# Two-layer adaptive-norm transformer with five attention branches, gated merge and MLP

A Trainium2 kernel in raw Bass, and a series of changes to it. Each change is traced through the code, then its result is given.

The SP queue streams weight chunks into `w_raw`, ACT rounds each into `w_hi`, GPSIMD forms the remainder `w_lo`, and PE accumulates three products per block in banks of `ps`, which has eight. Each of the two layers normalises, projects, runs five attention branches, merges them through sigmoid gates, applies an output projection and ends with an MLP taken in four quarters. In `norm`, DVE's `times` writes `n_b`, ACT applies scale and bias into `n_a` and the high half of `dst`, and DVE subtracts to get the low half. SBUF buffers stand at hand-set offsets, and many of them share bytes at different times. Counting semaphores such as `normed`, `modded`, `h_ready`, `w_used` and `bank_free` order the engines within a stage, and drained barriers separate the stages.

## The inputs

The reference program's inputs, by name, type and shape:

~~~text
x: float32 [1, 512, 1024]
c: float32 [1, 1024]
ctx: float32 [1, 256, 1024]
c_ctx: float32 [1024]
w_ada: float32 [2, 1024, 6144]
b_ada: float32 [2, 6144]
g_norm1: float32 [2, 1024]
g_norm2: float32 [2, 1024]
w_in: float32 [2, 1024, 6496]
g_mla_qa: float32 [2, 192]
w_mla_uq: float32 [2, 192, 384]
g_mla_kva: float32 [2, 128]
w_mla_ukv: float32 [2, 128, 512]
g_mla_q: float32 [2, 96]
g_mla_k: float32 [2, 96]
g_na_q: float32 [2, 64]
g_na_k: float32 [2, 64]
na_rpb: float32 [2, 4, 15, 31]
g_diff_q: float32 [2, 32]
g_diff_k: float32 [2, 32]
diff_lq1: float32 [2, 32]
diff_lk1: float32 [2, 32]
diff_lq2: float32 [2, 32]
diff_lk2: float32 [2, 32]
g_diff_sub: float32 [2, 64]
g_gqa_q: float32 [2, 64]
g_gqa_k: float32 [2, 64]
w_branch: float32 [2, 4, 256, 1024]
w_out: float32 [2, 1024, 1024]
w_up: float32 [2, 1024, 4096]
w_down: float32 [2, 4096, 1024]
~~~

## The kernel

This version passes the check below. Parts that the changes do not touch are left out, as marked.

~~~python
import math
from contextlib import ExitStack
import numpy as np
import concourse.bass as bass
from concourse import mybir
D, DEPTH, S, C = 1024, 2, 512, 256
T = S + C
P = 128
KT = D // P
GW, GR = 64, S // 64
HD, NH = 64, 4
QL, KVL, RD, NOPE, QK = 192, 128, 32, 64, 96
DD = 32
EPS = 1e-6
NEG = -1.0e30
GQA_ORDER = (0, 2, 1, 3)
NT, NTL = T // P, S // P
ZG = 480
NKVG, NQG = 3, 2
ZC = ZG * (NKVG + NQG)
CQ, NAQ, DQ, GQ, CKV, KR, NAK, NAV, DK, DV, GK, GV = np.cumsum(
    [0, 192, 256, 256, 256, 128, 32, 256, 256, 256, 256, 128]).tolist()
MLO = NAK
NZ, NP4, NO, NM = 20, 32, 8, 64
NCH = NZ + NP4 + NO + NM
SLOTS = 4
WMAX = 10 * P
ADA0 = 16
ADAN = 48
# ... lines 30 to 35 left out
SM = _o
def na_tiles(i):
    return list(range(max(i - 1, 0), min(i + 2, NTL)))
NA_KIND = [0, 1, 1, 2]
NA_TAB = [(0, 256), (256, 384), (640, 256)]
NA_SRC = [128, 0, 0]
def program(nc, a, out):
    f32, f32r = mybir.dt.float32, mybir.dt.float32r
    ALU, ACT, AX = mybir.AluOpType, mybir.ActivationFunctionType, mybir.AxisListType
    ctx = ExitStack()
    with ctx:
        sem = lambda name: ctx.enter_context(nc.semaphore(name))
        persistent = lambda name, shape, dt=f32: ctx.enter_context(nc.sbuf_tensor(name, shape, dt))
# ... lines 49 to 73 left out
        KB = 1024
        Z_END = NT * ZC * 4
        F1 = Z_END
        Y0 = F1 + 2 * KT * T * 4
        A0 = (nc.sbuf_usable_end - (Y0 + 25 * KB)) // 64 * 64
        assert nc.sbuf_base <= A0
        at = lambda name, off, shape, dt=f32: nc.alloc_sbuf_tensor_at(name, shape, dt, offset=A0 + off)
        z = at("z", 0, [P, NT, ZC])
        act0 = at("act0", 0, [P, 2, KT, T], f32r)
        act1 = at("act1", F1, [P, 2, KT, T], f32r)
        ada_init = at("ada_init", 0, [P, ADA0, KT * P])
        ada_acc0 = at("ada_acc0", Y0 + 6 * KB, [P, 2, KT * P])
        sig = at("sig", 48 * KB, [P, 2, T])
        y_sb = at("y_sb", Y0, [P, KT, T])
        n_a = at("n_a", Y0, [P, 2, T])
        n_b = at("n_b", Y0 + 6 * KB, [P, 2, T])
        r_sb = at("r_sb", Y0, [P, 2, T])
        q_sb = at("q_sb", Y0 + 6 * KB, [P, 2, T])
        tmp_z = [at("tmp_z0", Y0, [P, NT, 256]), at("tmp_z1", Y0 + 6 * KB, [P, NT, 256])]
        ss_z = at("ss_z", Y0 + 12 * KB, [P, 256])
        ukv_sb = at("ukv_sb", Y0 + 13 * KB, [P, 512])
        uq_sb = at("uq_sb", Y0 + 15 * KB, [P, 2, 384])
        rope_sb = at("rope_sb", Y0 + 18 * KB, [P, NTL, 192])
        small = at("small", Y0 + 21 * KB, [P, SM])
        A_ = F1
        cT = at("cT", A_ + 9 * KB, [P, 3, T])
        mlaq = at("mlaq", A_ + 24 * KB, [P, NT, 384])
        mlak = at("mlak", A_ + 33 * KB, [P, NT, 384])
        mlav = at("mlav", A_ + 42 * KB, [P, NT, 256])
        QT = at("QT", A_, [P, 2, T])
        KTr = at("KTr", A_ + 6 * KB, [P, 4, T])
# ... lines 105 to 112 left out
        ps = ctx.enter_context(nc.psum_tensor("ps", [P, 8, 512], f32))
# ... lines 114 to 161 left out
        PREP = [("cq", CQ, 1, 192, "qa", True, 0, 0), ("naq", NAQ, 4, 64, "nq", True, 0, 0),
# ... lines 163 to 165 left out
        NB = 2
# ... lines 167 to 177 left out
        BR = ("na", "diff0", "diff1", "gqa", "mla")
        HEADS = {"na": range(NH), "diff0": (0, 1), "diff1": (2, 3), "gqa": range(NH), "mla": range(NH)}
        PIECES = {"up": 3, "na": 4, "diff0": 3, "diff1": 3, "gqa": 4, "mla": 8}
        is_diff = lambda b: b.startswith("diff")
        TILE_ORDER = ((0, 4, 1, 5, 2, 3), (0, 1, 2, 3))
# ... lines 183 to 185 left out
        def unit_base(l, b):
            u = m = 0
            for k in range(DEPTH):
                for c in BR:
                    if (k, c) == (l, b):
                        return u, m
                    u += len(units[k][c])
                    m += len(units[k][c]) * nmaps[c]
        def piece_base(l, b, parity=None):
            count = lambda c: PIECES[c] if parity is None else (PIECES[c] + 1 - parity) // 2
            order = ("up",) + BR
            return (sum(count(c) for c in order) * l + sum(count(c) for c in order[:order.index(b)]))
        def key_tiles(b, t):
            if t >= NTL:
                return list(range(NTL, NT))
            return (na_tiles(t) if b == "na" else list(range(NTL))) + list(range(NTL, NT))
        def branch_view(b):
            return {"na": ((z, NAQ), (z, NAK), (z, NAV)), "diff0": ((z, DQ), (z, DK), (z, DV)),
                    "diff1": ((z, DQ + 128), (z, DK + 128), (z, DV)),
                    "gqa": ((z, GQ), (z, GK), (z, GV)), "mla": ((mlaq, 0), (mlak, 0), (mlav, 0))}[b]
        def up_pieces(l):
            return [(z, col, w, n, [(cT[0:w, i, :], None)]) for i, (col, w, n) in
                    enumerate(((CQ, P, ntq(l)), (CQ + P, 64, ntq(l)), (CKV, P, NT)))]
        def pieces(l, b):
            (qs, q0), (ks, k0), _ = branch_view(b)
            if b == "mla":
                return ([(qs, q0 + 96 * h, 96, ntq(l), [(QTm[0:96, h, :], None)]) for h in range(4)]
                        + [(ks, k0 + 96 * h, 96, NT, [(KTm[0:96, h, :], None)]) for h in range(4)])
            nq = 1 if is_diff(b) else 2
            per, m0 = (4, 2) if is_diff(b) else (2, 0)
            parts = {"na": ((0, (0, 1)), (1, (0, 1))), "gqa": ((0, (0,)), (0, (1,)))}.get(b, ((0, (0, 1)), (0, (2, 3))))
            return ([(qs, q0 + 128 * j, 128, ntq(l), [(QT[:, j, :], None)]) for j in range(nq)]
                    + [(ks, k0 + 128 * j, 128, NT, [(KTr[:, per * j + i, :], row_mask[:, m0 + i:m0 + i + 1])
                                                    for i in kept]) for j, kept in parts])
        def o_dest(b, h, t):
            if b == "gqa":
                h = GQA_ORDER[h]
            c0 = {"na": NAQ, "diff0": DQ, "diff1": DQ, "gqa": GQ, "mla": MLO}[b] + 64 * h
            return z[:, t, c0:c0 + 64]
        def qk_operands(b, h, mp, t):
            q = slice(t * P, t * P + P)
            if b == "mla":
                return QTm[0:96, h, q], KTm[0:96, h, :]
            if is_diff(b):
                return QT[:, 0, q], KTr[:, (h % 2) * 2 + mp, :]
            if b == "na":
                return QT[:, h // 2, q], KTr[:, h, :]
            return QT[:, h // 2, q], KTr[:, h % 2, :]
        def v_slice(b, h, kt):
            (vs, v0) = branch_view(b)[2]
            hv = h % 2 if b == "gqa" else h
            return vs[:, kt, v0 + 64 * hv:v0 + 64 * hv + 64]
        S_BANK = [0, 2]
        PT_BANK, O_BANK = 4, 6
        ZBANKS = 6
        NSTEP = NP4 + NO + NM
# ... lines 242 to 245 left out
        ADA_STEPS = (1, 3, 5, 9, 11, 13)
        LAST_PHASE = 1 + 4 * DEPTH
        n_up = lambda l: up_base(l) + len(up_list(l))
        ROOT_UNIT = (18, 13)
# ... lines 250 to 252 left out
        PH = {"pe": pe_phase, "act": act_phase, "dve": dve_phase}
        def barrier(eng, me):
            eng.drain().then_inc(PH[me], 1)
            phase[me] += 1
            for other in PH:
                if other != me:
                    eng.wait_ge(PH[other], phase[me])
        CH0 = lambda l: l * NCH
        def scale_rows(e, link, src, c0, heads, d, nt, ss, g):
            v = src[:, 0:nt, c0:c0 + heads * d].rearrange("p t (h d) -> p t h d", d=d)
            link(e.tensor_tensor(v, v, ss.unsqueeze(3).to_broadcast([P, nt, heads, d]), ALU.mult))
            o, w = GO[g]
            gb = small[:, o:o + w].unsqueeze(1).unsqueeze(1).to_broadcast([P, nt, heads, d])
            link(e.tensor_tensor(v, v, gb, ALU.mult))
# ... lines 267 to 279 left out
        def _(sp):
            for dst, src in ((c_sb, a["cT"]), (b_sb, a["b_ada"]), (gn_sb, a["gn"]), (ident, a["ident"])):
                sp.dma_start(dst[:], src).then_inc(const_in, 16)
            for j in (2, 0, 3, 1):
                if j == 1:
                    sp.dma_start(x_sb[:], a["xT"]).then_inc(x_in, 16)
                n = ADA0 // 4
                sp.dma_start(ada_init[:, j * n:(j + 1) * n, :],
                             a["w_ada"][j * n:(j + 1) * n].rearrange("j p n -> p j n")).then_inc(ada_first[j], 16)
            def load(c, src, width, k):
                if not isinstance(c, int) or c >= 2:
                    sp.wait_ge(w_ready, c - 1)
                sp.dma_start(w_raw[:, k, 0:width], src).then_inc(w_in[k], 16)
            for l in range(DEPTH):
# ... lines 294 to 307 left out
            sp.wait_ge(dve_phase, LAST_PHASE)
            sp.dma_start(out, x_sb[:, :, 0:S]).then_inc(out_done, 16)
            sp.wait_ge(out_done, 16)
        @block.gpsimd
        def _(pool):
            chain = [0]
            def link(ins):
                chain[0] += 1
                ins.then_inc(pool_step, 1)
                pool.wait_ge(pool_step, chain[0])
            def sums(src, c0, heads, d, nt, tmp, ss):
                v, w = src[:, 0:nt, c0:c0 + heads * d], tmp[:, 0:nt, 0:heads * d]
                link(nc.gpsimd.tensor_tensor(w, v, v, ALU.mult))
                w = w.rearrange("p t (h d) -> p t h d", d=d)
                ss = ss if len(ss.shape) == 3 else ss.rearrange("p (t h) -> p t h", h=heads)
                n = d
                while n % 2 == 0:
                    n = n // 2
                    link(nc.gpsimd.tensor_tensor(w[:, :, :, 0:n], w[:, :, :, 0:n], w[:, :, :, n:2 * n], ALU.add))
                for i in range(1, n):
                    link(nc.gpsimd.tensor_tensor(w[:, :, :, 0:1], w[:, :, :, 0:1], w[:, :, :, i:i + 1], ALU.add))
                link(nc.gpsimd.tensor_scalar(ss, w[:, :, :, 0], 1.0 / d, EPS, ALU.mult, ALU.add))
            def low(c, width, k):
                pool.wait_ge(w_rounded, c + 1)
                nc.gpsimd.tensor_tensor(w_lo[:, k, 0:width], w_raw[:, k % 2, 0:width],
                                        w_hi[:, k, 0:width].bitcast(f32), ALU.subtract).then_inc(w_ready, 1)
            for l in range(DEPTH):
                c0 = CH0(l)
# ... lines 336 to 374 left out
        def residual(l, part, m, sg, p):
            for i, (t0, tn) in enumerate(sg):
                ins = nc.vector.scalar_tensor_tensor(
                    x_sb[:, m, t0:t0 + tn], ps[:, 3 * p + 2 * i, 0:tn], mod[:, l, part * KT + m, i:i + 1],
                    x_sb[:, m, t0:t0 + tn], ALU.mult, ALU.add)
            ins.then_inc(bank_free, 1)
        @block.scalar
        def _(act):
            chain = [0]
            def link(ins):
                chain[0] += 1
                ins.then_inc(act_step, 1)
                act.wait_ge(act_step, chain[0])
            def high(c, width, k, first=False):
                act.wait_ge(w_in[k % 2], (c // 2) * 16 + 16 if isinstance(c, int) else c * 8 + (16 - 8 * (k % 2)))
                if not first:
                    act.wait_ge(w_used, c - 3)
                nc.scalar.activation(w_hi[:, k, 0:width], w_raw[:, k % 2, 0:width], ACT.Copy).then_inc(w_rounded, 1)
            def square(f, kt, tt):
                if kt >= 3:
                    act.wait_ge(sq_added, stat_base(f)[1] + kt - 2)
                nc.scalar.activation(n_a[:, kt % 2, 0:tt] if kt else rstd[:, 0:tt], x_sb[:, kt, 0:tt],
                                     ACT.Square).then_inc(sq_ready, 1)
            def roots_of_sums(f, sg):
                act.wait_ge(ssq_done, f + 1)
                for i, (t0, tn) in enumerate(sg):
                    nc.scalar.activation(rstd[:, t0:t0 + tn], ps[:, i, 0:tn], ACT.Sqrt, bias=eps_sb[:, 0:1],
                                         scale=1.0 / D).then_inc(std_ready, 1)
            def norm(l, which, dst, sg):
                n = norm_no["act"]
                for kt in range(KT):
                    act.wait_ge(normed, n * KT + kt + 1)
                    if kt >= 2:
                        act.wait_ge(h_ready, n * KT + kt - 1)
                    for v, (t0, tn) in enumerate(sg):
                        ins = nc.scalar.activation(n_a[:, kt % 2, t0:t0 + tn], n_b[:, kt % 2, t0:t0 + tn], ACT.Identity,
                                                   bias=mod[:, l, (3 * which) * KT + kt, v:v + 1],
                                                   scale=nscale[:, l, which, kt, v:v + 1])
                        if v < len(sg) - 1:
                            continue
                        link(ins)
                    tt = sg[-1][0] + sg[-1][1]
                    nc.scalar.activation(dst[:, 0, kt, 0:tt], n_a[:, kt % 2, 0:tt], ACT.Copy).then_inc(modded, 1)
                norm_no["act"] += 1
            act.wait_ge(const_in, 16 * 4)
            nc.scalar.activation(csig[:], c_sb[:], ACT.Sigmoid).then_inc(c_sig, 1)
            act.wait_ge(x_in, 16)
            for kt in range(KT):
                square(0, kt, T)
            roots_of_sums(0, both)
            for c in range(SLOTS):
                high(c, 2 * ZG, c, first=True)
            barrier(act, "act")
            for l in range(DEPTH):
                sg, c0 = segs(l), CH0(l)
                for dst, src in ((small, a["small"][l:l + 1, :].to_broadcast([P, SM])), (rope_sb, a["rope"]),
                                 (uq_sb, a["uq"][l]), (ukv_sb, a["ukv"][l])):
                    act.dma_start(dst[:], src).then_inc(late_in, 16)
                if l:
                    roots_of_sums(2 * l, both)
                norm(l, 0, act1, both)
                def roots(k):
                    act.wait_ge(ss_ready, l * NB + k + 1)
                    for p in (p for p in PREP if p[7] == k):
                        s0 = ss_off[p[0]]
                        s1 = s0 + (ntq(l) if p[5] else NT) * p[2]
                        ins = nc.scalar.activation(ss_z[:, s0:s1], ss_z[:, s0:s1], ACT.Sqrt)
                    ins.then_inc(rt_ready, 1)
                for g in range(5):
                    n = zt(l, g)
                    for tt in range(n):
                        if tt == 2 and g in (2, 4):
                            roots(g // 2 - 1)
                        if tt == n - 2:
                            for i in range(4 if g < 4 else 2):
                                cc = 4 * g + 4 + i
                                high(c0 + cc, 2 * ZG if cc < NZ else WMAX, cc % SLOTS)
                        k = zbase(l, g) + tt
                        act.wait_ge(z_prod, k + 1)
                        nc.scalar.activation(z[:, tt, g * ZG:(g + 1) * ZG], ps[:, k % ZBANKS, 0:ZG],
                                             ACT.Copy).then_inc(z_copied, 1)
                act.wait_ge(lam_s, l + 1)
                nc.scalar.activation(lam_t[:, 2:4], lam_t[:, 0:2], ACT.Exp).then_inc(lam_e, 1)
                def copy_pieces(todo, base):
                    for i, (src, col, w, n, dsts) in enumerate(todo):
                        if i % 2 == 0:
                            continue
                        act.wait_ge(piece_t, base + i + 1)
                        piece = flat[0:w, S_BANK[1] * 512:S_BANK[1] * 512 + n * P]
                        for dst, keep in dsts:
                            ins = nc.scalar.activation(dst[:, 0:n * P], piece, ACT.Copy,
                                                       scale=1.0 if keep is None else keep)
                        ins.then_inc(piece_a, 1)
# ... lines 468 to 474 left out
                for b in BR:
                    ub, mb = unit_base(l, b)
                    us = units[l][b]
                    def exps(u):
# ... lines 479 to 482 left out
                        for mp in range(nmaps[b]):
# ... lines 484 to 488 left out
                            W = P * len(kts)
                            if b == "na" and t < NTL:
                                L = W - C
# ... lines 492 to 498 left out
                    def pt_copy(u):
                        W = P * len(key_tiles(b, us[u][1]))
                        act.wait_ge(pt_ready, ub + u + 1)
                        if ub + u >= 2:
                            act.wait_ge(o_ready, ub + u - 1)
                        nc.scalar.activation(PTs[:, u % 2, 0:W], flat[:, PT_BANK * 512:PT_BANK * 512 + W],
                                             ACT.Copy).then_inc(pt_copied, 1)
                    exps(0)
                    for u in range(len(us)):
# ... lines 508 to 523 left out
                for i in range(8):
                    act.wait_ge(ot_ready, l * 8 + i + 1)
                    tn = ntq(l) * P
                    src = flat[:, (i % 3) * 1024:(i % 3) * 1024 + tn]
                    nc.scalar.activation(act1[:, 0, i, 0:tn], src, ACT.Copy).then_inc(ot_hi, 1)
                barrier(act, "act")
                norm(l, 0, act0, sg)
                s0b, cb = l * NSTEP, c0 + NZ
                ada_on = l == 0
                if ada_on:
                    for n in range(2):
                        act.dma_start(ada_w[:, n, :], a["w_ada"][ADA0 + n]).then_inc(ada_in[n], 16)
                def reload_ada(m, pair):
                    act.wait_ge(ada_summed, m * 2 + (2 + pair + 1))
                    for i in range(2):
                        act.dma_start(ada_w[:, i, :], a["w_ada"][m * 4 + (ADA0 + 2 * (pair + 1) + i)]).then_inc(ada_in[i], 16)
                def gates(m, first):
                    for bb in range(4):
                        act.wait_ge(w_used, m * 4 + (cb + bb + 1))
                        p = bb % 2
                        for i, (t0, tn) in enumerate(sg):
                            ins = nc.scalar.activation(sig[:, p, t0:t0 + tn],
                                                       ps[:, 3 * p, 0:tn] if i == 0 else ps[:, 3 * p + 2, 0:tn], ACT.Sigmoid)
                        ins.then_inc(sig_ready, 1)
                        high(m * 4 + (cb + bb + 4), WMAX, bb)
                        if ada_on and bb == (2 if first else 1):
                            reload_ada(m, 0)
                        if ada_on and bb == 3:
                            reload_ada(m, 1)
                gates(0, True)
                with act.Fori(1, KT) as m:
                    gates(m, False)
                barrier(act, "act")
                tt = sg[-1][0] + sg[-1][1]
                for kt in range(KT):
                    nc.scalar.activation(act0[:, 0, kt, 0:tt], y_sb[:, kt, 0:tt], ACT.Copy).then_inc(y_hi, 1)
                cb += NP4
                act.wait_ge(y_ready, (l + 1) * KT)
                for j in range(NO):
                    high(cb + j + 4, KT * P, j % SLOTS)
                    act.wait_ge(bank_free, 2 + l * NSTEP + NP4 + j + 1)
                    square(2 * l + 1, j, tt)
                barrier(act, "act")
                roots_of_sums(2 * l + 1, sg)
                norm(l, 1, act1, sg)
                cb += NO
                def quarter(q, last):
                    for j in range(16):
                        c = q * 16 + (cb + j)
                        act.wait_ge(w_used, c + 1)
                        if j < 8:
                            p = j % 2
# ... lines 576 to 579 left out
                            act.wait_ge(relu_ready, q * 8 + (l * 32 + j + 1))
                            nc.scalar.activation(act0[:, 0, j, 0:tt], r_sb[:, p, 0:tt], ACT.Square).then_inc(a_hi, 1)
                        if not last:
                            high(c + 4, KT * P, j % SLOTS)
# ... lines 584 to 587 left out
                        if last and j >= 8 and l + 1 < DEPTH:
                            act.wait_ge(bank_free, 2 + l * NSTEP + NP4 + NO + 16 * q + j + 1)
                            square(2 * l + 2, j - 8, tt)
                        if ada_on and j - 1 in ADA_STEPS and not (last and j - 1 == ADA_STEPS[-1]):
                            n = ADA_STEPS.index(j - 1)
                            act.wait_ge(ada_summed, q * 6 + (2 + NP4 // 2 + n + 1))
                            for i in range(2):
                                act.dma_start(ada_w[:, i, :], a["w_ada"][q * 12 + (ADAN + 2 * n + 2 + i)]).then_inc(ada_in[i], 16)
                with act.Fori(0, 3) as q:
                    quarter(q, False)
# ... lines 598 to 600 left out
        def _(dve):
            chain = [0]
            def link(ins):
                chain[0] += 1
                ins.then_inc(dve_step, 1)
                dve.wait_ge(dve_step, chain[0])
            tt_op = nc.vector.tensor_tensor
            def row_products(w, acc, n, count):
                for kt in range(KT):
                    for v in range(2):
                        o = acc[:, v, :].rearrange("p (n c) -> p n c", c=P)
                        wk = w[:, 0:n, kt * P:(kt + 1) * P]
                        if kt == 0:
                            ins = nc.vector.tensor_scalar(o, wk, csilu[:, kt, v:v + 1], None, ALU.mult)
                        else:
                            dve.wait_ge(ada_step, count + (2 * kt + v - 1))
                            ins = nc.vector.scalar_tensor_tensor(o, wk, csilu[:, kt, v:v + 1], o, ALU.mult, ALU.add)
                        ins.then_inc(ada_summed if (kt, v) == (KT - 1, 1) else ada_step, 1)
            def take_mod(l, j0, j1):
                src = ada_ps[:, l * 2 * ADAN + 2 * j0:l * 2 * ADAN + 2 * j1].rearrange("p (j v) -> p j v", v=2)
                link(tt_op(mod[:, l, j0:j1, :], src, b_sb[:, l, j0:j1].unsqueeze(2).to_broadcast([P, j1 - j0, 2]), ALU.add))
            def take_scale(l, which):
                j0 = (3 * which + 1) * KT
                link(nc.vector.tensor_scalar(nscale[:, l, which, :, :], mod[:, l, j0:j0 + KT, :], 1.0, None, ALU.add))
                link(tt_op(nscale[:, l, which, :, :], nscale[:, l, which, :, :],
                           gn_sb[:, l, which, :].unsqueeze(2).to_broadcast([P, KT, 2]), ALU.mult))
            def add_square(f, kt, tt):
                r, a_ = stat_base(f)
                dve.wait_ge(sq_ready, r + kt + 1)
                if kt >= 2:
                    dve.wait_ge(sq_added, a_ + kt - 1)
                tt_op(rstd[:, 0:tt], rstd[:, 0:tt], n_a[:, kt % 2, 0:tt], ALU.add).then_inc(sq_added, 1)
            def inverse_roots(f, tt):
                dve.wait_ge(std_ready, 2 * f + 2 if tt == T else 2 * f + 1)
                link(nc.vector.reciprocal(rstd[:, 0:tt], rstd[:, 0:tt]))
            def norm(l, which, dst, sg):
                n = norm_no["dve"]
                tt = sg[-1][0] + sg[-1][1]
                def times(kt):
                    if kt >= 2:
                        dve.wait_ge(modded, n * KT + kt - 1)
                    tt_op(n_b[:, kt % 2, 0:tt], x_sb[:, kt, 0:tt], rstd[:, 0:tt], ALU.mult).then_inc(normed, 1)
                times(0)
                for kt in range(KT):
                    if kt + 1 < KT:
                        times(kt + 1)
                    dve.wait_ge(modded, n * KT + kt + 1)
                    tt_op(dst[:, 1, kt, 0:tt], n_a[:, kt % 2, 0:tt], dst[:, 0, kt, 0:tt].bitcast(f32),
                          ALU.subtract).then_inc(h_ready, 1)
                norm_no["dve"] += 1
            def sums(src, c0, heads, d, nt, tmp, ss):
                v = src[:, 0:nt, c0:c0 + heads * d]
                w = tmp[:, 0:nt, 0:heads * d]
                link(tt_op(w, v, v, ALU.mult))
                link(nc.vector.tensor_reduce(ss, w.rearrange("p t (h d) -> p t h d", d=d), AX.X, ALU.add))
                return nc.vector.tensor_scalar(ss, ss, 1.0 / d, EPS, ALU.mult, ALU.add)
            def inverse(ss, mul):
                link(nc.vector.reciprocal(ss, ss))
                if mul != 1.0:
                    link(nc.vector.tensor_scalar(ss, ss, mul, None, ALU.mult))
            nc.vector.memset(ones[:], 1.0)
            link(nc.vector.memset(row_mask[:], 0.0))
            for i in range(2):
                nc.vector.memset(row_mask[64 * i:64 * i + 64, i:i + 1], 1.0)
# ... lines 665 to 667 left out
            link(ins)
            dve.drain().then_inc(bank_free, 2)
            dve.wait_ge(c_sig, 1)
            dve.wait_ge(const_in, 16 * 4)
            tt_op(csilu[:], c_sb[:], csig[:], ALU.mult).then_inc(c_ready, 1)
            dve.wait_ge(c_ready, 1)
            for j in range(2):
# ... lines 675 to 683 left out
            for l in range(DEPTH):
# ... lines 685 to 690 left out
                def copy_pieces(todo, base, i0, i1):
                    for i in range(i0, min(i1, len(todo)), 2):
                        src, col, w, n, dsts = todo[i]
                        dve.wait_ge(piece_t, base + i + 1)
                        piece = flat[0:w, S_BANK[0] * 512:S_BANK[0] * 512 + n * P]
                        for dst, keep in dsts:
                            if keep is None:
                                ins = nc.vector.tensor_copy(dst[:, 0:n * P], piece)
                            else:
                                ins = nc.vector.tensor_scalar(dst[:, 0:n * P], piece, keep, None, ALU.mult)
                        ins.then_inc(piece_c, 1)
# ... lines 702 to 730 left out
                for i in range(len(up_list(l))):
# ... lines 732 to 734 left out
                    if kind == "q":
                        nc.vector.tensor_copy(mlaq[:, t, :], ps[:, bank, 0:384]).then_inc(up_copied, 1)
                    else:
                        nc.vector.tensor_copy(mlak[:, t, :].rearrange("p (h d) -> p h d", d=QK)[:, :, 0:NOPE],
                                              ps[:, bank, 0:256].rearrange("p (h d) -> p h d", d=NOPE))
                        nc.vector.tensor_copy(mlak[:, t, :].rearrange("p (h d) -> p h d", d=QK)[:, :, NOPE:QK],
                                              z[:, t, KR:KR + RD].unsqueeze(1).to_broadcast([P, NH, RD]))
                        nc.vector.tensor_copy(mlav[:, t, :], ps[:, bank, 256:512]).then_inc(up_copied, 1)
                dve.wait_ge(lam_e, l + 1)
                link(tt_op(neglam[:], lam_t[:, 3:4], lam_t[:, 2:3], ALU.subtract))
# ... lines 745 to 747 left out
                for b in BR:
                    ub, mb = unit_base(l, b)
                    us = units[l][b]
                    def maxima(u):
                        h, t = us[u]
                        kts = key_tiles(b, t)
                        W = P * len(kts)
# ... lines 755 to 759 left out
                        for mp in range(nmaps[b]):
# ... lines 761 to 763 left out
                            if b == "na" and t < NTL:
                                L = W - C
# ... lines 766 to 772 left out
                                nc.vector.scalar_tensor_tensor(nmax[:, e, 0, 0:1], nmax[:, e, 1, 0:1], -1.0,
                                                               nmax[:, e, 1, 1:2], ALU.mult, ALU.min).then_inc(max_ready, 1)
                            else:
                                nc.vector.tensor_reduce(nmax[:, e, mp, 0:1], s[:, 0:W], AX.X, ALU.max,
                                                        negate=True).then_inc(max_ready, 1)
                    def combine(u):
                        e = (ub + u) % 8
                        W = P * len(key_tiles(b, us[u][1]))
                        dve.wait_ge(exp_done, mb + 2 * u + 2)
                        link(nc.vector.reciprocal(rinv[:, e, :], rsum[:, e, :, 0]))
                        link(nc.vector.scalar_tensor_tensor(rinv[:, e, 1:2], rinv[:, e, 1:2], neglam[:, 0:1],
                                                            rsum[:, e, 0, 0:1], ALU.mult, ALU.mult))
                        nc.vector.scalar_tensor_tensor(Pp[u % 2][:, 0:W], Pq[u % 2][:, 0:W], rinv[:, e, 1:2],
                                                       Pp[u % 2][:, 0:W], ALU.mult, ALU.add).then_inc(diff_done, 1)
                    def outputs(u):
                        h, t = us[u]
# ... lines 789 to 795 left out
                        nc.vector.tensor_scalar(o_dest(b, h, t), ps[:, O_BANK + u % 2, 0:HD],
                                                rinv[:, e, 0:1], None, ALU.mult).then_inc(o_done, 1)
                    nb = BR[BR.index(b) + 1] if b != BR[-1] else None
                    maxima(0)
                    if is_diff(b):
                        combine(0)
                    for u in range(len(us)):
# ... lines 803 to 816 left out
                        if u == ROOT_UNIT[l] + 1 and b == "gqa":
                            dve.wait_ge(sub_roots, l + 1)
                            link(nc.vector.reciprocal(ss_z[:, 0:4 * ntq(l)], ss_z[:, 0:4 * ntq(l)]))
                            nc.vector.tensor_scalar(ss_z[:, 0:4 * ntq(l)], ss_z[:, 0:4 * ntq(l)], 1.0 - lam_init, None,
                                                    ALU.mult).then_inc(sub_inv, 1)
                    if nb:
                        copy_pieces(pieces(l, nb), piece_base(l, nb), 2, PIECES[nb])
                    outputs(len(us) - 1)
                for i in range(8):
                    dve.wait_ge(ot_hi, l * 8 + i + 1)
                    tn = ntq(l) * P
                    src = flat[:, (i % 3) * 1024:(i % 3) * 1024 + tn]
                    tt_op(act1[:, 1, i, 0:tn], src, act1[:, 0, i, 0:tn].bitcast(f32), ALU.subtract).then_inc(ot_lo, 1)
                barrier(dve, "dve")
                norm(l, 0, act0, sg)
                fb = 2 + l * NSTEP
                tt = sg[-1][0] + sg[-1][1]
                def gate(m, first):
                    for bb in range(4):
                        p = bb % 2
                        dve.wait_ge(sig_ready, m * 4 + (l * NP4 + bb + 1))
                        for i, (t0, tn) in enumerate(sg):
                            src = ps[:, 3 * p + 1, 0:tn] if i == 0 else ps[:, 3 * p + 2, C:2 * C]
                            dst = y_sb[:, m, t0:t0 + tn] if bb == 0 else sig[:, p, t0:t0 + tn]
                            ins = tt_op(dst, sig[:, p, t0:t0 + tn], src, ALU.mult)
                        if bb:
                            ins.then_inc(gated, 1)
                            dve.wait_ge(gated, m * 3 + (l * 24 + bb))
                            ins = tt_op(y_sb[:, m, 0:tt], y_sb[:, m, 0:tt], sig[:, p, 0:tt], ALU.add)
                        ins.then_inc(bank_free, 1)
# ... lines 847 to 904 left out
                if l == 0:
                    dve.wait_ge(ada_used, (NP4 + ADAN) // 2)
                    take_mod(1, 0, ADAN)
                    take_scale(1, 0)
# ... lines 909 to 911 left out
        def _(pe):
            mm, tr = nc.tensor.matmul, nc.tensor.transpose
            def sum_squares(f, sg):
                pe.wait_ge(sq_ready, stat_base(f + 1)[0])
                pe.wait_ge(sq_added, stat_base(f + 1)[1])
                for i, (t0, tn) in enumerate(sg):
                    ins = mm(ps[:, i, 0:tn], ones[:], rstd[:, t0:t0 + tn], start=True, stop=True)
                ins.then_inc(ssq_done, 1)
            def chunk_products(outs, slot, kts, act_t, act_kt, sg, before=None):
                for i, kt in enumerate(kts):
                    if before:
                        before(i)
                    for n, (w, h) in enumerate(((w_hi, 0), (w_hi, 1), (w_lo, 0))):
                        for o, (t0, tn) in zip(outs, sg):
                            ins = mm(o[:, 0:tn], w[:, slot, kt * P:kt * P + P], act_t[:, h, act_kt + i, t0:t0 + tn],
                                     start=i == 0 and n == 0, stop=i == len(kts) - 1 and n == 2)
                return ins
            def column_sums(acc, n, col):
                for i in range(n):
                    for v in range(2):
                        ins = mm(col(2 * i + v), acc[:, v, i * P:(i + 1) * P], ones[:, 0:1], start=True, stop=True)
                return ins
            pe.wait_ge(const_in, 16 * 4)
            pe.wait_ge(c_ready, 1)
            for j in range(KT):
                if j == 4:
                    pe.wait_ge(ada_summed, 2)
                    column_sums(ada_acc0, KT, lambda i: ada_ps[:, 2 * KT + i:2 * KT + i + 1])
                    sum_squares(0, both)
# ... lines 941 to 946 left out
            for l in range(DEPTH):
# ... lines 948 to 951 left out
                for g in range(5):
                    n = zt(l, g)
                    step = n if g == 0 else 2
                    for tt in range(0, n, step):
# ... lines 956 to 958 left out
                        for kt in range(KT):
                            if tt == 0 and kt % 2 == 0:
                                pe.wait_ge(w_ready, c0 + 4 * g + kt // 2 + 1)
                            if g == 0 and tt == 0:
                                pe.wait_ge(h_ready, h_base(l) + kt + 1)
                            slot, w0 = (4 * g + kt // 2) % SLOTS, (kt % 2) * ZG
                            for ti in tiles:
# ... lines 966 to 971 left out
                            if tt == n - step and kt % 2 == 1:
                                if kt < KT - 1:
                                    ins.then_inc(w_used, 1)
                                else:
                                    pe.drain().then_inc(w_used, 1)
                def transpose_piece(i, piece, base, maps):
                    src, col, w, n, _ = piece
# ... lines 979 to 989 left out
                def bases(b):
                    return piece_base(l, b, 0), piece_base(l, b, 1)
                def wait_pieces(b):
                    pe.wait_ge(piece_c, bases(b)[0] + (PIECES[b] + 1) // 2)
                    pe.wait_ge(piece_a, bases(b)[1] + PIECES[b] // 2)
# ... lines 995 to 1012 left out
                for b in BR:
# ... lines 1014 to 1044 left out
                    def values(u):
                        h, t = us[u]
                        kts = key_tiles(b, t)
                        pe.wait_ge(pt_copied, ub + u + 1)
                        if ub + u >= 2:
                            pe.wait_ge(o_done, ub + u - 1)
                        for j, kt in enumerate(kts):
                            ins = mm(ps[:, O_BANK + u % 2, 0:HD], PTs[:, u % 2, j * P:j * P + P],
                                     v_slice(b, h, kt), start=j == 0, stop=j == len(kts) - 1)
                        ins.then_inc(o_ready, 1)
# ... lines 1055 to 1070 left out
                    values(len(us) - 1)
                pe.wait_ge(o_done, unit_base(l, BR[-1])[0] + len(units[l][BR[-1]]))
                pe.wait_ge(sub_prepared, l + 1)
                for i in range(8):
# ... lines 1075 to 1082 left out
                cb, fb = c0 + NZ, 2 + l * NSTEP
                def two_chunks(c, f, slot, h, which, width):
                    pe.wait_ge(w_ready, c + 2)
                    pe.wait_ge(bank_free, f)
                    for kt in range(KT):
                        pe.wait_ge(h_ready, h_base(l) + which * KT + kt + 1)
                        for p in range(2):
                            for n, (w, half) in enumerate(((w_hi, 0), (w_hi, 1), (w_lo, 0))):
                                for o, (t0, tn) in zip((ps[:, 3 * p, :], ps[:, 3 * p + 2, 0:width]), sg):
                                    ins = mm(o[:, 0:tn], w[:, slot + p, kt * P:kt * P + P], h[:, half, kt, t0:t0 + tn],
                                             start=kt == 0 and n == 0, stop=kt == KT - 1 and n == 2)
                    return ins
                def gated_branches(m, first):
                    for bb in range(4):
                        p = bb % 2
                        if first and bb == 0:
                            two_chunks(cb, fb, 0, act0, 1, C)
                        elif not (first and bb == 1):
                            pe.wait_ge(w_ready, m * 4 + (cb + bb + 1))
                            pe.wait_ge(bank_free, m * 4 + (fb + bb - 1))
                            chunk_products([ps[:, 3 * p, :], ps[:, 3 * p + 2, 0:C]], bb, range(8), act0, 0, sg)
                        chunk_products([ps[:, 3 * p + 1, :], ps[:, 3 * p + 2, C:2 * C]], bb, range(8, 10), act1, 2 * bb,
                                       sg).then_inc(w_used, 1)
                        if l == 0 and bb == 0 and not first:
                            pair_columns(m, -1)
                        if l == 0 and bb == 2:
                            pair_columns(m, 0)
                def pair_columns(m, pair):
                    pe.wait_ge(ada_summed, m * 2 + (2 + pair + 1))
                    column_sums(ada_acc, 2, lambda i: ada_ps[:, bass.ds(m * 8 + (2 * ADA0 + 4 * pair + i), 1)]
                                ).then_inc(ada_used, 1)
                gated_branches(0, True)
                with pe.Fori(1, KT) as m:
                    gated_branches(m, False)
                if l == 0:
                    pair_columns(KT, -1)
                barrier(pe, "pe")
                cb, fb = cb + NP4, fb + NP4
                for j in range(NO):
                    p = j % 2
                    pe.wait_ge(w_ready, cb + j + 1)
                    pe.wait_ge(bank_free, fb + j - 1)
                    def y_rows(kt):
                        pe.wait_ge(y_ready, l * KT + kt + 1)
                    chunk_products([ps[:, 3 * p, :], ps[:, 3 * p + 2, :]], j % SLOTS, range(8), act0, 0, sg,
                                   y_rows if j == 0 else None).then_inc(w_used, 1)
                barrier(pe, "pe")
                sum_squares(2 * l + 1, sg)
                cb, fb = cb + NO, fb + NO
                def quarter(q, first):
                    for j in range(16):
                        p = j % 2
                        def a_rows(kt):
                            pe.wait_ge(a_ready, q * 8 + (l * 32 + kt + 1))
                        if first and j == 0:
                            two_chunks(cb, fb, 0, act1, 2, C).then_inc(w_used, 2)
                        elif not (first and j == 1):
                            pe.wait_ge(w_ready, q * 16 + (cb + j + 1))
                            pe.wait_ge(bank_free, q * 16 + (fb + j - 1))
                            chunk_products([ps[:, 3 * p, :], ps[:, 3 * p + 2, :]], j % SLOTS, range(8),
                                           act1 if j < 8 else act0, 0, sg, a_rows if j == 8 else None).then_inc(w_used, 1)
                        if l == 0 and j - 2 in ADA_STEPS:
                            n = ADA_STEPS.index(j - 2)
                            pe.wait_ge(ada_summed, q * 6 + (2 + NP4 // 2 + n + 1))
                            column_sums(ada_acc, 2, lambda i: ada_ps[:, bass.ds(q * 24 + (2 * ADAN + 4 * n + i), 1)]
                                        ).then_inc(ada_used, 1)
                quarter(0, True)
                with pe.Fori(1, 4) as q:
                    quarter(q, False)
                barrier(pe, "pe")
def kernel(x, c, ctx, c_ctx, w_ada, b_ada, g_norm1, g_norm2, w_in, g_mla_qa, w_mla_uq, g_mla_kva, w_mla_ukv,
# ... lines 1154 to 1157 left out
    L = DEPTH
# ... lines 1159 to 1166 left out
    def tiles(w, cols):
        l, k, n = w.shape
        return w.reshape(l, k // P, P, n // cols, cols).transpose(0, 3, 2, 1, 4).reshape(l, n // cols, P, -1)
# ... lines 1170 to 1217 left out
    aps = {k: nc.dram_tensor("in_" + k, v.shape, mybir.dt.from_np(v.dtype), kind="ExternalInput").ap() for k, v in arrays.items()}
    out = nc.dram_tensor("out", (P, KT, S), mybir.dt.float32, kind="ExternalOutput").ap()
# ... lines 1220 to 1226 left out
~~~

## The check

Each version is built for the chip and then run in the instruction-level simulator with its race detector on. The run must end, and the outputs must be finite and agree with the reference within bounds. A version can fail by a data race (a PSUM bank conflict among them), a semaphore race, a deadlock, NaN or inf, wrong values, a read of memory that it has not written, or a refusal by the build. The simulator fills memory that was never written with NaN and refuses most reads of bytes that still belong to an earlier tile.

## Change 1, to the kernel above

~~~diff
--- before.py
+++ after.py
@@ -86,7 +86,7 @@
         sig = at("sig", 48 * KB, [P, 2, T])
         y_sb = at("y_sb", Y0, [P, KT, T])
         n_a = at("n_a", Y0, [P, 2, T])
-        n_b = at("n_b", Y0 + 6 * KB, [P, 2, T])
+        n_b = at("n_b", Y0, [P, 4, T])
         r_sb = at("r_sb", Y0, [P, 2, T])
         q_sb = at("q_sb", Y0 + 6 * KB, [P, 2, T])
         tmp_z = [at("tmp_z0", Y0, [P, NT, 256]), at("tmp_z1", Y0 + 6 * KB, [P, NT, 256])]
@@ -404,17 +404,10 @@
                 n = norm_no["act"]
                 for kt in range(KT):
                     act.wait_ge(normed, n * KT + kt + 1)
-                    if kt >= 2:
-                        act.wait_ge(h_ready, n * KT + kt - 1)
                     for v, (t0, tn) in enumerate(sg):
-                        ins = nc.scalar.activation(n_a[:, kt % 2, t0:t0 + tn], n_b[:, kt % 2, t0:t0 + tn], ACT.Identity,
-                                                   bias=mod[:, l, (3 * which) * KT + kt, v:v + 1],
-                                                   scale=nscale[:, l, which, kt, v:v + 1])
-                        if v < len(sg) - 1:
-                            continue
-                        link(ins)
-                    tt = sg[-1][0] + sg[-1][1]
-                    nc.scalar.activation(dst[:, 0, kt, 0:tt], n_a[:, kt % 2, 0:tt], ACT.Copy).then_inc(modded, 1)
+                        ins = nc.scalar.activation(dst[:, 0, kt, t0:t0 + tn], n_b[:, kt % 4, t0:t0 + tn], ACT.Identity,
+                                                   bias=mod[:, l, (3 * which) * KT + kt, v:v + 1])
+                    ins.then_inc(modded, 1)
                 norm_no["act"] += 1
             act.wait_ge(const_in, 16 * 4)
             nc.scalar.activation(csig[:], c_sb[:], ACT.Sigmoid).then_inc(c_sig, 1)
@@ -637,16 +630,23 @@
                 n = norm_no["dve"]
                 tt = sg[-1][0] + sg[-1][1]
                 def times(kt):
-                    if kt >= 2:
-                        dve.wait_ge(modded, n * KT + kt - 1)
-                    tt_op(n_b[:, kt % 2, 0:tt], x_sb[:, kt, 0:tt], rstd[:, 0:tt], ALU.mult).then_inc(normed, 1)
+                    if kt >= 4:
+                        dve.wait_ge(h_ready, n * KT + kt - 3)
+                    for v, (t0, tn) in enumerate(sg):
+                        ins = nc.vector.scalar_tensor_tensor(
+                            n_b[:, kt % 4, t0:t0 + tn], x_sb[:, kt, t0:t0 + tn], nscale[:, l, which, kt, v:v + 1],
+                            rstd[:, t0:t0 + tn], ALU.mult, ALU.mult)
+                    ins.then_inc(normed, 1)
                 times(0)
                 for kt in range(KT):
                     if kt + 1 < KT:
                         times(kt + 1)
                     dve.wait_ge(modded, n * KT + kt + 1)
-                    tt_op(dst[:, 1, kt, 0:tt], n_a[:, kt % 2, 0:tt], dst[:, 0, kt, 0:tt].bitcast(f32),
-                          ALU.subtract).then_inc(h_ready, 1)
+                    for v, (t0, tn) in enumerate(sg):
+                        ins = nc.vector.scalar_tensor_tensor(
+                            dst[:, 1, kt, t0:t0 + tn], n_b[:, kt % 2, t0:t0 + tn], mod[:, l, (3 * which) * KT + kt, v:v + 1],
+                            dst[:, 0, kt, t0:t0 + tn].bitcast(f32), ALU.add, ALU.subtract)
+                    ins.then_inc(h_ready, 1)
                 norm_no["dve"] += 1
             def sums(src, c0, heads, d, nt, tmp, ss):
                 v = src[:, 0:nt, c0:c0 + heads * d]
@@ -1096,13 +1096,18 @@
                     for bb in range(4):
                         p = bb % 2
                         if first and bb == 0:
-                            two_chunks(cb, fb, 0, act0, 1, C)
+                            pe.wait_ge(w_ready, cb + 2)
+                            pe.wait_ge(bank_free, fb)
+                            for b2 in range(2):
+                                chunk_products([ps[:, 3 * b2 + 1, :], ps[:, 3 * b2 + 2, C:2 * C]], b2, range(8, 10),
+                                               act1, 2 * b2, sg)
+                            two_chunks(cb, fb, 0, act0, 1, C).then_inc(w_used, 2)
                         elif not (first and bb == 1):
                             pe.wait_ge(w_ready, m * 4 + (cb + bb + 1))
                             pe.wait_ge(bank_free, m * 4 + (fb + bb - 1))
                             chunk_products([ps[:, 3 * p, :], ps[:, 3 * p + 2, 0:C]], bb, range(8), act0, 0, sg)
-                        chunk_products([ps[:, 3 * p + 1, :], ps[:, 3 * p + 2, C:2 * C]], bb, range(8, 10), act1, 2 * bb,
-                                       sg).then_inc(w_used, 1)
+                            chunk_products([ps[:, 3 * p + 1, :], ps[:, 3 * p + 2, C:2 * C]], bb, range(8, 10), act1, 2 * bb,
+                                           sg).then_inc(w_used, 1)
                         if l == 0 and bb == 0 and not first:
                             pair_columns(m, -1)
                         if l == 0 and bb == 2:
~~~

The change gives `n_b` four slots over the `n_a` and old `n_b` ranges, has DVE apply `nscale`, lets ACT write `dst` directly, and issues the first two `act1` products before `two_chunks`. Two things are to be checked: whether the C:2C sums and `w_used` counts stay right around `two_chunks`, and whether the final subtraction in DVE's `norm` reads the `n_b` slot that `times(kt)` filled.

The early `act1` products write `ps[:, 3 * b2 + 1, :]` and `ps[:, 3 * b2 + 2, C:2 * C]`, and each group reaches its `stop` before `two_chunks` begins. The `start` matmuls of `two_chunks` into columns 0:C of banks 2 and 5 clear written bits over the whole bank. By the Trainium skill's page PSUM — Partial Sum Buffer they leave data alone, and nothing accumulates onto C:2C afterwards. `then_inc(w_used, 2)` replaces two increments of 1, and `bb == 1` now issues none. Sums and counts hold.

`times(kt)` fills slot `kt % 4` and ACT reads `kt % 4`, while the subtraction reads `n_b[:, kt % 2, t0:t0 + tn]`. In the first norm, `kt = 2` therefore reads slot 0. DVE next issues `times(4)`, which writes slot 0 behind `dve.wait_ge(h_ready, n * KT + kt - 3)`. That value is 1, met by the subtraction of `kt = 0`; the `kt = 2` read signals the third increment.

No wait orders that read before the write, which is a data race. The slot also still holds block 0, a wrong value on a chip too, but one seen only when outputs are compared.

Verdict: it fails with a data race.

Result: the version failed with a data race.

~~~text
RaceCondition: Single-core race (core 0)
WRITE(n_b_57) without proper synchronization with prior op READ(n_b_57) which is DVE instruction #66, but this WRITE is only synchronized with DVE instructions through #61.
Prior Instruction I-4095 : DVE TensorScalarPtr wait:S[modded]>=3 out=[dt.float32r@act1_51_set+7680:[[12288, 128], [1, 512]]] in=[dt.float32@n_b_57_set:[[3072, 128], [1, 512]], dt.float32@mod_set+4:[[192, 128], [1, 1]], dt.float32@act1_51_set+1536:[[12288, 128], [1, 512]]] op0=AluOpType.add reverse0=False op1=AluOpType.subtract reverse1=False apply_transpose=False is_tensor_scalar_addr=False is_scalar_tensor_tensor=True is_tensor_tensor_scan=False negate_second_output=False 
[cut]
~~~

## Change 2, to the kernel above

~~~diff
--- before.py
+++ after.py
@@ -404,17 +404,10 @@
                 n = norm_no["act"]
                 for kt in range(KT):
                     act.wait_ge(normed, n * KT + kt + 1)
-                    if kt >= 2:
-                        act.wait_ge(h_ready, n * KT + kt - 1)
                     for v, (t0, tn) in enumerate(sg):
-                        ins = nc.scalar.activation(n_a[:, kt % 2, t0:t0 + tn], n_b[:, kt % 2, t0:t0 + tn], ACT.Identity,
-                                                   bias=mod[:, l, (3 * which) * KT + kt, v:v + 1],
-                                                   scale=nscale[:, l, which, kt, v:v + 1])
-                        if v < len(sg) - 1:
-                            continue
-                        link(ins)
-                    tt = sg[-1][0] + sg[-1][1]
-                    nc.scalar.activation(dst[:, 0, kt, 0:tt], n_a[:, kt % 2, 0:tt], ACT.Copy).then_inc(modded, 1)
+                        ins = nc.scalar.activation(dst[:, 0, kt, t0:t0 + tn], n_b[:, kt % 2, t0:t0 + tn], ACT.Identity,
+                                                   bias=mod[:, l, (3 * which) * KT + kt, v:v + 1])
+                    ins.then_inc(modded, 1)
                 norm_no["act"] += 1
             act.wait_ge(const_in, 16 * 4)
             nc.scalar.activation(csig[:], c_sb[:], ACT.Sigmoid).then_inc(c_sig, 1)
@@ -637,16 +630,21 @@
                 n = norm_no["dve"]
                 tt = sg[-1][0] + sg[-1][1]
                 def times(kt):
-                    if kt >= 2:
-                        dve.wait_ge(modded, n * KT + kt - 1)
-                    tt_op(n_b[:, kt % 2, 0:tt], x_sb[:, kt, 0:tt], rstd[:, 0:tt], ALU.mult).then_inc(normed, 1)
+                    for v, (t0, tn) in enumerate(sg):
+                        ins = nc.vector.scalar_tensor_tensor(
+                            n_b[:, kt % 2, t0:t0 + tn], x_sb[:, kt, t0:t0 + tn], nscale[:, l, which, kt, v:v + 1],
+                            rstd[:, t0:t0 + tn], ALU.mult, ALU.mult)
+                    ins.then_inc(normed, 1)
                 times(0)
                 for kt in range(KT):
                     if kt + 1 < KT:
                         times(kt + 1)
                     dve.wait_ge(modded, n * KT + kt + 1)
-                    tt_op(dst[:, 1, kt, 0:tt], n_a[:, kt % 2, 0:tt], dst[:, 0, kt, 0:tt].bitcast(f32),
-                          ALU.subtract).then_inc(h_ready, 1)
+                    for v, (t0, tn) in enumerate(sg):
+                        ins = nc.vector.scalar_tensor_tensor(
+                            dst[:, 1, kt, t0:t0 + tn], n_b[:, kt % 2, t0:t0 + tn], mod[:, l, (3 * which) * KT + kt, v:v + 1],
+                            dst[:, 0, kt, t0:t0 + tn].bitcast(f32), ALU.add, ALU.subtract)
+                    ins.then_inc(h_ready, 1)
                 norm_no["dve"] += 1
             def sums(src, c0, heads, d, nt, tmp, ss):
                 v = src[:, 0:nt, c0:c0 + heads * d]
@@ -1096,13 +1094,18 @@
                     for bb in range(4):
                         p = bb % 2
                         if first and bb == 0:
-                            two_chunks(cb, fb, 0, act0, 1, C)
+                            pe.wait_ge(w_ready, cb + 2)
+                            pe.wait_ge(bank_free, fb)
+                            for b2 in range(2):
+                                chunk_products([ps[:, 3 * b2 + 1, :], ps[:, 3 * b2 + 2, C:2 * C]], b2, range(8, 10),
+                                               act1, 2 * b2, sg)
+                            two_chunks(cb, fb, 0, act0, 1, C).then_inc(w_used, 2)
                         elif not (first and bb == 1):
                             pe.wait_ge(w_ready, m * 4 + (cb + bb + 1))
                             pe.wait_ge(bank_free, m * 4 + (fb + bb - 1))
                             chunk_products([ps[:, 3 * p, :], ps[:, 3 * p + 2, 0:C]], bb, range(8), act0, 0, sg)
-                        chunk_products([ps[:, 3 * p + 1, :], ps[:, 3 * p + 2, C:2 * C]], bb, range(8, 10), act1, 2 * bb,
-                                       sg).then_inc(w_used, 1)
+                            chunk_products([ps[:, 3 * p + 1, :], ps[:, 3 * p + 2, C:2 * C]], bb, range(8, 10), act1, 2 * bb,
+                                           sg).then_inc(w_used, 1)
                         if l == 0 and bb == 0 and not first:
                             pair_columns(m, -1)
                         if l == 0 and bb == 2:
~~~

The change keeps two `n_b` slots, drops `times`'s `modded` wait, moves `nscale` to DVE, has ACT write `dst` directly, and issues the first two `act1` products before `two_chunks`. Two things are to be checked: whether every read of an `n_b` slot by either engine is ordered before `times` rewrites it, and whether the C:2C sums survive the `start` matmuls of `two_chunks`.

DVE's queue runs `times(0)`, `times(1)`, the wait for `modded` 1, the subtraction of `kt = 0`, then `times(2)`. Slot 0 of `n_b` is filled by `times(0)`, read by ACT and by that subtraction, and rewritten by `times(2)`. ACT's read is covered: its `ins.then_inc(modded, 1)` is awaited by `dve.wait_ge(modded, n * KT + kt + 1)`, ahead of `times(2)`.

The subtraction's own read of `n_b[:, kt % 2, t0:t0 + tn]` finishes with `h_ready`, and `times` waits on nothing. In the kernel above the subtraction read `n_a`, so DVE's `norm` did not read these slots. Here the first reuse of slot 0 is a write with no wait after DVE's read, a data race in the first norm. The check's rule is broken, and whether a chip would go wrong is left open: the Trainium skill's page VectorE: DVE Perf Modes reports same-engine harm for a read after a write, while here the read is the earlier entry of a strict FIFO queue.

The C:2C groups reach `stop` before `two_chunks`; its `start` clears bits and not data, so those sums survive.

Verdict: it fails with a data race.

Result: the version failed with a data race.

~~~text
RaceCondition: Single-core race (core 0)
WRITE(n_b_57) without proper synchronization with prior op READ(n_b_57) which is DVE instruction #58, but this WRITE is only synchronized with DVE instructions through #55.
Prior Instruction I-4085 : DVE TensorScalarPtr wait:S[modded]>=1 out=[dt.float32r@act1_51_set+6144:[[12288, 128], [1, 512]]] in=[dt.float32@n_b_57_set:[[1536, 128], [1, 512]], dt.float32@mod_set:[[192, 128], [1, 1]], dt.float32@act1_51_set:[[12288, 128], [1, 512]]] op0=AluOpType.add reverse0=False op1=AluOpType.subtract reverse1=False apply_transpose=False is_tensor_scalar_addr=False is_scalar_tensor_tensor=True is_tensor_tensor_scan=False negate_second_output=False 
[cut]
~~~

## Change 3, to the kernel above

This one passes the check and is taken as given; later changes start from it.

~~~diff
--- before.py
+++ after.py
@@ -86,7 +86,7 @@
         sig = at("sig", 48 * KB, [P, 2, T])
         y_sb = at("y_sb", Y0, [P, KT, T])
         n_a = at("n_a", Y0, [P, 2, T])
-        n_b = at("n_b", Y0 + 6 * KB, [P, 2, T])
+        n_b = at("n_b", Y0, [P, 4, T])
         r_sb = at("r_sb", Y0, [P, 2, T])
         q_sb = at("q_sb", Y0 + 6 * KB, [P, 2, T])
         tmp_z = [at("tmp_z0", Y0, [P, NT, 256]), at("tmp_z1", Y0 + 6 * KB, [P, NT, 256])]
@@ -404,17 +404,10 @@
                 n = norm_no["act"]
                 for kt in range(KT):
                     act.wait_ge(normed, n * KT + kt + 1)
-                    if kt >= 2:
-                        act.wait_ge(h_ready, n * KT + kt - 1)
                     for v, (t0, tn) in enumerate(sg):
-                        ins = nc.scalar.activation(n_a[:, kt % 2, t0:t0 + tn], n_b[:, kt % 2, t0:t0 + tn], ACT.Identity,
-                                                   bias=mod[:, l, (3 * which) * KT + kt, v:v + 1],
-                                                   scale=nscale[:, l, which, kt, v:v + 1])
-                        if v < len(sg) - 1:
-                            continue
-                        link(ins)
-                    tt = sg[-1][0] + sg[-1][1]
-                    nc.scalar.activation(dst[:, 0, kt, 0:tt], n_a[:, kt % 2, 0:tt], ACT.Copy).then_inc(modded, 1)
+                        ins = nc.scalar.activation(dst[:, 0, kt, t0:t0 + tn], n_b[:, kt % 4, t0:t0 + tn], ACT.Identity,
+                                                   bias=mod[:, l, (3 * which) * KT + kt, v:v + 1])
+                    ins.then_inc(modded, 1)
                 norm_no["act"] += 1
             act.wait_ge(const_in, 16 * 4)
             nc.scalar.activation(csig[:], c_sb[:], ACT.Sigmoid).then_inc(c_sig, 1)
@@ -637,16 +630,23 @@
                 n = norm_no["dve"]
                 tt = sg[-1][0] + sg[-1][1]
                 def times(kt):
-                    if kt >= 2:
-                        dve.wait_ge(modded, n * KT + kt - 1)
-                    tt_op(n_b[:, kt % 2, 0:tt], x_sb[:, kt, 0:tt], rstd[:, 0:tt], ALU.mult).then_inc(normed, 1)
+                    if kt >= 4:
+                        dve.wait_ge(h_ready, n * KT + kt - 3)
+                    for v, (t0, tn) in enumerate(sg):
+                        ins = nc.vector.scalar_tensor_tensor(
+                            n_b[:, kt % 4, t0:t0 + tn], x_sb[:, kt, t0:t0 + tn], nscale[:, l, which, kt, v:v + 1],
+                            rstd[:, t0:t0 + tn], ALU.mult, ALU.mult)
+                    ins.then_inc(normed, 1)
                 times(0)
                 for kt in range(KT):
                     if kt + 1 < KT:
                         times(kt + 1)
                     dve.wait_ge(modded, n * KT + kt + 1)
-                    tt_op(dst[:, 1, kt, 0:tt], n_a[:, kt % 2, 0:tt], dst[:, 0, kt, 0:tt].bitcast(f32),
-                          ALU.subtract).then_inc(h_ready, 1)
+                    for v, (t0, tn) in enumerate(sg):
+                        ins = nc.vector.scalar_tensor_tensor(
+                            dst[:, 1, kt, t0:t0 + tn], n_b[:, kt % 4, t0:t0 + tn], mod[:, l, (3 * which) * KT + kt, v:v + 1],
+                            dst[:, 0, kt, t0:t0 + tn].bitcast(f32), ALU.add, ALU.subtract)
+                    ins.then_inc(h_ready, 1)
                 norm_no["dve"] += 1
             def sums(src, c0, heads, d, nt, tmp, ss):
                 v = src[:, 0:nt, c0:c0 + heads * d]
@@ -1103,19 +1103,13 @@
                             chunk_products([ps[:, 3 * p, :], ps[:, 3 * p + 2, 0:C]], bb, range(8), act0, 0, sg)
                         chunk_products([ps[:, 3 * p + 1, :], ps[:, 3 * p + 2, C:2 * C]], bb, range(8, 10), act1, 2 * bb,
                                        sg).then_inc(w_used, 1)
-                        if l == 0 and bb == 0 and not first:
-                            pair_columns(m, -1)
-                        if l == 0 and bb == 2:
-                            pair_columns(m, 0)
-                def pair_columns(m, pair):
-                    pe.wait_ge(ada_summed, m * 2 + (2 + pair + 1))
-                    column_sums(ada_acc, 2, lambda i: ada_ps[:, bass.ds(m * 8 + (2 * ADA0 + 4 * pair + i), 1)]
-                                ).then_inc(ada_used, 1)
+                        if l == 0 and bb % 2 == 1:
+                            pe.wait_ge(ada_summed, m * 2 + (2 + bb // 2 + 1))
+                            column_sums(ada_acc, 2, lambda i: ada_ps[:, bass.ds(m * 8 + (2 * ADA0 + 2 * (bb - 1) + i), 1)]
+                                        ).then_inc(ada_used, 1)
                 gated_branches(0, True)
                 with pe.Fori(1, KT) as m:
                     gated_branches(m, False)
-                if l == 0:
-                    pair_columns(KT, -1)
                 barrier(pe, "pe")
                 cb, fb = cb + NP4, fb + NP4
                 for j in range(NO):
~~~

## Change 4, on top of change 3

~~~diff
--- before.py
+++ after.py
@@ -1096,20 +1096,31 @@
                     for bb in range(4):
                         p = bb % 2
                         if first and bb == 0:
-                            two_chunks(cb, fb, 0, act0, 1, C)
+                            pe.wait_ge(w_ready, cb + 2)
+                            pe.wait_ge(bank_free, fb)
+                            for b2 in range(2):
+                                chunk_products([ps[:, 3 * b2 + 1, :], ps[:, 3 * b2 + 2, C:2 * C]], b2, range(8, 10),
+                                               act1, 2 * b2, sg)
+                            two_chunks(cb, fb, 0, act0, 1, C).then_inc(w_used, 2)
                         elif not (first and bb == 1):
                             pe.wait_ge(w_ready, m * 4 + (cb + bb + 1))
                             pe.wait_ge(bank_free, m * 4 + (fb + bb - 1))
                             chunk_products([ps[:, 3 * p, :], ps[:, 3 * p + 2, 0:C]], bb, range(8), act0, 0, sg)
-                        chunk_products([ps[:, 3 * p + 1, :], ps[:, 3 * p + 2, C:2 * C]], bb, range(8, 10), act1, 2 * bb,
-                                       sg).then_inc(w_used, 1)
-                        if l == 0 and bb % 2 == 1:
-                            pe.wait_ge(ada_summed, m * 2 + (2 + bb // 2 + 1))
-                            column_sums(ada_acc, 2, lambda i: ada_ps[:, bass.ds(m * 8 + (2 * ADA0 + 2 * (bb - 1) + i), 1)]
-                                        ).then_inc(ada_used, 1)
+                            chunk_products([ps[:, 3 * p + 1, :], ps[:, 3 * p + 2, C:2 * C]], bb, range(8, 10), act1, 2 * bb,
+                                           sg).then_inc(w_used, 1)
+                        if l == 0 and bb == 0 and not first:
+                            pair_columns(m, -1)
+                        if l == 0 and bb == 2:
+                            pair_columns(m, 0)
+                def pair_columns(m, pair):
+                    pe.wait_ge(ada_summed, m * 2 + (2 + pair + 1))
+                    column_sums(ada_acc, 2, lambda i: ada_ps[:, bass.ds(m * 8 + (2 * ADA0 + 4 * pair + i), 1)]
+                                ).then_inc(ada_used, 1)
                 gated_branches(0, True)
                 with pe.Fori(1, KT) as m:
                     gated_branches(m, False)
+                if l == 0:
+                    pair_columns(KT, -1)
                 barrier(pe, "pe")
                 cb, fb = cb + NP4, fb + NP4
                 for j in range(NO):
~~~

The change issues the first two chunks' `act1` products before `two_chunks`, raises `w_used` by two after it, and restores the later `pair_columns` placement. Two things are to be checked: whether the finished C:2C sums keep their data when `two_chunks` starts groups in the same banks, and whether each `pair_columns` call reads the matching `ada_acc` pair without a circular wait through `ada_used`.

`b2 = 0` writes bank 1 and columns 256:512 of bank 2, and `b2 = 1` bank 4 and the same columns of bank 5. Both groups stop before `two_chunks` writes banks 0 and 3 and columns 0:256 of banks 2 and 5. A `start` there clears bits across the bank but leaves unwritten bytes, and nothing adds to C:2C later. By the Trainium skill's page TensorE: Matmul & The Clock Gate, matmuls complete in program order, so `then_inc(w_used, 2)` covers these sums too. The early `act1` reads no longer follow `h_ready` waits, but they follow the layer's first barrier, which ACT and DVE reach after writing `act1` and which PE shares, since `barrier` waits for every engine in `PH`; PE's call is among the lines left out. With `bb == 1` silent, the total stays 2.

Number the pairs k = 0 to 15. `pair_columns(m, 0)` is k = 2m and `pair_columns(m + 1, -1)` is k = 2m + 1. Both wait for `ada_summed` k + 3, two earlier sums plus pairs 0 to k, and write from column 32 + 4k. The last call waits for 18. Sixteen `ada_used` increments plus 24 in `quarter` make DVE's 40.

Each call follows its chunk's `w_used`. Call points and thresholds equal the printed passing kernel's, and `two_chunks`' new neighbours add no different wait, so no circle through `ada_used` arises.

Verdict: it passes the check.

Result: the version passed the check.
